# A change to a kernel

A Trainium2 kernel in raw Bass. Each change is traced through the code before it is run; then its result is given, and at the end why.

## The inputs

From the reference program:

~~~python
D_MODEL = 1024
BATCH = 1
SEQ = 2048
DEPTH = 2
CHUNK = 64
HEAD_DIM = 64
RMS_EPS = 1e-6
ATTN_SCALE = HEAD_DIM ** -0.5
A_HEADS = 4
A_V_DIM = 2 * HEAD_DIM
A_QK = A_HEADS * 2 * HEAD_DIM
A_WIDTH = A_HEADS * A_V_DIM
A_Q_BLOCK = 128
B_HEADS = 8
B_KV_HEADS = 2
B_GROUP = B_HEADS // B_KV_HEADS
B_WIDTH = B_HEADS * HEAD_DIM
B_KV = B_KV_HEADS * HEAD_DIM
WINDOW = 128
WINDOW_CHUNKS = WINDOW // CHUNK
T5_BUCKETS = 32
T5_MAX_DIST = 128
C_HEADS = 16
C_WIDTH = C_HEADS * HEAD_DIM
C_LEFT_CHUNKS = 8
C_BAND = (C_LEFT_CHUNKS + 1) * CHUNK
C_REL_CLIP = 128
EVEN_SIZES = (A_QK, A_QK, A_WIDTH, A_WIDTH, B_WIDTH, B_KV, B_KV, B_WIDTH)
EVEN_IN = 2 * A_QK + 2 * A_WIDTH + 2 * B_WIDTH + 2 * B_KV
EVEN_OUT = A_WIDTH + B_WIDTH
ODD_IN = 4 * C_WIDTH
N_EVEN = (DEPTH + 1) // 2
N_ODD = DEPTH // 2
kernel_name = 'chunk_causal_hybrid_diffattn_swa_chunkattn'
_drawn_inputs = setup_inputs
def setup_inputs(seed: int = 0) -> dict:
    key = jax.random.key(seed)
    ks = jax.random.split(key, 12)
    def nrm(k, shape, scale):
        return jax.random.normal(k, shape, jnp.float32) * scale
    return {
        'x': nrm(ks[0], (BATCH, SEQ, D_MODEL), 1.0),
        'norm_g': 1.0 + nrm(ks[1], (DEPTH, D_MODEL), 0.02),
        'final_g': 1.0 + nrm(ks[2], (D_MODEL,), 0.02),
        't5_table': nrm(ks[3], (T5_BUCKETS, A_HEADS + B_HEADS), 0.2),
        'w_in_even': nrm(ks[4], (N_EVEN, D_MODEL, EVEN_IN), D_MODEL ** -0.5),
        'w_out_even': nrm(ks[5], (N_EVEN, EVEN_OUT, D_MODEL), EVEN_OUT ** -0.5),
        'lam_params': nrm(ks[6], (N_EVEN, 4, HEAD_DIM), 0.1),
        'subln_g': 1.0 + nrm(ks[7], (N_EVEN, A_V_DIM), 0.02),
        'sinks': nrm(ks[8], (N_EVEN, B_HEADS), 0.5),
        'w_in_odd': nrm(ks[9], (N_ODD, D_MODEL, ODD_IN), D_MODEL ** -0.5),
        'w_out_odd': nrm(ks[10], (N_ODD, C_WIDTH, D_MODEL), C_WIDTH ** -0.5),
        'c_rel_bias': nrm(ks[11], (N_ODD, C_HEADS, 2 * C_REL_CLIP + 1), 0.2),
    }
def setup_inputs(seed=0):
    import zlib
    import numpy as np
    out = dict(_drawn_inputs(seed))
    spreads = {}
    factors = {'norm_g': 4.019, 'final_g': 7.758, 'subln_g': 8.0, 'sinks': 64.0, 'c_rel_bias': 7.612}
    for name, (base, spread) in spreads.items():
        noise = np.random.default_rng([zlib.crc32(name.encode()), seed]).standard_normal(out[name].shape)
        drawn = base * np.exp(spread * noise) if base else spread * noise
        out[name] = jnp.asarray(drawn.astype(out[name].dtype))
    for name, factor in factors.items():
        out[name] = (out[name] * factor).astype(out[name].dtype)
    return out
~~~

## The kernel

This version passes the check below. Parts that the changes do not touch are left out, as marked.

~~~python
from contextlib import ExitStack
import concourse.bass as bass
from concourse import mybir
F32 = mybir.dt.float32
F32R = mybir.dt.float32r
ALU = mybir.AluOpType
ACT = mybir.ActivationFunctionType
AX = mybir.AxisListType
P = 128
SEQ, D = 2048, 1024
KC = D // P
TILES = SEQ // P
BLK = 512
NBLK = SEQ // BLK
TPB = BLK // P
HD = 64
EPS = 1e-6
SCALE = HD ** -0.5
A_HEADS, B_HEADS, B_GROUP, C_HEADS = 4, 8, 4, 16
# ... lines 20 to 27 stand in the diff
WMAX = 320
def t5_runs():
    half = BUCKETS // 2
# ... lines 31 to 37 left out
    for i in range(REL):
        b = bucket(i - 255)
        if runs and runs[-1][2] == b:
            runs[-1][1] += 1
        else:
            runs.append([i, 1, b])
# ... lines 44 to 49 stand in the diff
        self.semaphores = []
    def clear_before(self, eng):
        for sem in self.before.semaphores if self.before else []:
            eng.sem_clear(sem)
    def sb(self, name, shape, dt=F32):
        return self.ctx.enter_context(self.nc.sbuf_tensor(f"{self.name}_{name}", shape, dt))
    def ps(self, name, shape):
        return self.ctx.enter_context(self.nc.psum_tensor(f"{self.name}_{name}", shape, F32))
    def sem(self, name):
        self.semaphores.append(self.ctx.enter_context(self.nc.semaphore(f"{self.name}_{name}")))
        return self.semaphores[-1]
    def sems(self, name, n):
        return [self.sem(f"{name}{i}") for i in range(n)]
def prepare(nc, before, keep, src, scr):
    with ExitStack() as ctx:
        st = Stage(nc, ctx, "prep", before)
# ... lines 66 to 69 left out
        tab_a = st.sb("tab_a", [A_HEADS, BUCKETS])
        tab_b = st.sb("tab_b", [B_HEADS, BUCKETS])
        tab_c = st.sb("tab_c", [C_HEADS, 2 * CLIP + 1])
        row_a = st.sb("row_a", [A_HEADS, REL])
        row_b = st.sb("row_b", [B_HEADS, REL])
        row_c = st.sb("row_c", [C_HEADS, REL])
        sub_g = st.sb("sub_g", [P, 1])
        loaded, stored = st.sem("loaded"), st.sem("stored")
        ident_set, rows_set, chain, dots_set, exps_set = (st.sem(x) for x in ("ident_set", "rows_set", "chain", "dots_set", "exps_set"))
# ... lines 79 to 109 left out
        def _(dve):
            links = [0]
            def link(ins):
                links[0] += 1
                ins.then_inc(chain, 1)
                dve.wait_ge(chain, links[0])
            dve.wait_ge(loaded, 96)
            link(nc.vector.tensor_tensor(prod[:, :, :], lam_sb[:, 0:4:2, :], lam_sb[:, 1:4:2, :], ALU.mult))
            nc.vector.reduce_sum(dots[:, :], prod[:, :, :], AX.X).then_inc(dots_set, 1)
            for row, tab, heads in ((row_a, tab_a, A_HEADS), (row_b, tab_b, B_HEADS)):
                for start, length, b in t5_runs():
                    last = nc.vector.tensor_copy(row[:, start:start + length], tab[:, b:b + 1].to_broadcast([heads, length]))
                link(last)
# ... lines 123 to 132 stand in the diff
            link(nc.vector.tensor_scalar(keep["nlam"][:, :], keep["nlam"][:, :], -LAM_INIT, None, ALU.add))
        return st
def project(nc, before, name, keep, x_dram, g_dram, w_dram, qk, gates, v_cols, qh, ql, gt, v_dram):
    with ExitStack() as ctx:
        st = Stage(nc, ctx, name, before)
# ... lines 138 to 142 left out
        hi_out = st.sb("hi_out", [P, 2, BLK], F32R)
        lo_out = st.sb("lo_out", [P, 2, BLK], F32R)
# ... lines 145 to 148 left out
        ssq, mean, root, inv = (st.sb(x, [P, TILES]) for x in ("ssq", "mean", "root", "inv"))
        turned = [st.ps(f"turned{i}", [P, KC, P]) for i in range(2)]
# ... lines 151 to 155 left out
        sq_done, mean_done, root_done, inv_done, xn_done, turned_done, h_hi_done, h_lo_done = (
            st.sem(x) for x in ("sq_done", "mean_done", "root_done", "inv_done", "xn_done", "turned_done", "h_hi_done", "h_lo_done"))
        w_loaded, w_hi_done, w_lo_done = (st.sem(x) for x in ("w_loaded", "w_hi_done", "w_lo_done"))
        mm_done, act_done, dve_done = (st.sem(x) for x in ("mm_done", "act_done", "dve_done"))
        stored_a, stored_b = st.sems("stored_a", 2), st.sems("stored_b", 2)
        held_pool = st.sem("held_pool")
# ... lines 162 to 169 stand in the diff
        for turns, slabs in v_cols:
            groups.append((turns, [("v", parts, out) for parts, out in slabs]))
        def units_of(slab):
            kind, parts, _ = slab
            return TILES if kind == "v" else NBLK * (sum(p[2] for p in parts) // P)
# ... lines 175 to 197 left out
        def act_unit(act, slab, v, du_, k, turn):
            kind, parts, _ = slab
            buf = v % 2
            act.wait_ge(mm_done, v + 1 + du_ * turn)
            if v >= 2:
# ... lines 203 to 210 stand in the diff
                n = sum(p[2] for p in parts) // 2
                nc.scalar.activation(f_out[:, buf, 0:n], ps[:, 0:n], ACT.Copy).then_inc(act_done, 1)
        def dve_unit(dve, slab, v, du_, k, turn):
            kind, parts, _ = slab
            buf = v % 2
            dve.wait_ge(act_done, v + 1 + du_ * turn)
            if v >= 2:
# ... lines 218 to 225 stand in the diff
                n = sum(p[2] for p in parts) // 2
                nc.vector.tensor_copy(f_out[:, buf, n:2 * n], ps[:, n:2 * n]).then_inc(dve_done, 1)
        @block.gpsimd
        def _(pool):
            st.clear_before(pool)
            def body(slab, s, ds_, u, du_, turn, before):
# ... lines 232 to 234 left out
                at = 0
# ... lines 236 to 247 left out
                nc.gpsimd.tensor_tensor(w_lo[:, s % 2, 0:KC * n], w_raw[:, 0:KC * n], w_hi[:, s % 2, 0:KC * n].bitcast(F32),
                                        ALU.subtract).then_inc(w_lo_done, 1)
            each_slab(pool, body)
        @block.sync
        def _(sp):
            if norm:
                sp.dma_start(g_sb[:, :], g_dram.partition_broadcast(P)).then_inc(g_loaded, 16)
# ... lines 255 to 261 stand in the diff
                    sp.wait_ge(act_done, v + 1 + du_ * turn)
                    sp.dma_start(qh[rows, b * BLK:(b + 1) * BLK], hi_out[:, buf, :].bitcast(F32)).then_inc(stored_a[buf], 16)
                    sp.wait_ge(dve_done, v + 1 + du_ * turn)
                    sp.dma_start(ql[rows, b * BLK:(b + 1) * BLK], lo_out[:, buf, :].bitcast(F32)).then_inc(stored_b[buf], 16)
                elif kind == "gate":
# ... lines 267 to 269 left out
                    for part, sem in enumerate((stored_a[buf], stored_b[buf])):
                        at = part * BLK // 2
# ... lines 272 to 321 left out
                        act_unit(act, slab, u + k, du_, k, turn)
            each_slab(act, body)
        @block.vector
# ... lines 325 to 330 stand in the diff
            if norm:
                dve.wait_ge(g_loaded, 16)
                mean_square(0)
# ... lines 334 to 341 stand in the diff
                        mean_square(t + 1)
                if t == 0:
                    dve.wait_ge(w_hi_done, 1)
                    nc.vector.tensor_tensor(w_lo[:, 0, 0:n], w_raw[:, 0:n], w_hi[:, 0, 0:n].bitcast(F32), ALU.subtract).then_inc(w_lo_done, 1)
# ... lines 346 to 358 left out
        def _(pe):
# ... lines 360 to 369 left out
            def body(slab, s, ds_, u, du_, turn, before):
# ... lines 371 to 373 left out
                for k in range(units_of(slab)):
# ... lines 375 to 384 left out
                    for c in range(KC):
                        for wt, ht in ((w_hi, h_hi), (w_hi, h_lo), (w_lo, h_hi)):
# ... lines 387 to 390 left out
                            else:
                                b, cc = divmod(k, n // P)
                                last = nc.tensor.matmul(acc[v % 4][:, :], wt[:, half, c * n + cc * P:c * n + (cc + 1) * P],
# ... lines 394 to 397 left out
def toeplitz(row_dram, head):
    one = row_dram[head:head + 1, 0:1]
    return bass.AP(tensor=one.tensor, offset=one.offset, ap=[[1, P], [1, NEAR]])
def diff_attn(nc, before, keep, scr):
    with ExitStack() as ctx:
        st = Stage(nc, ctx, "a", before)
# ... lines 404 to 418 stand in the diff
        inv_sum = st.sb("inv_sum", [P, 4, 2])
        ratio = st.sb("ratio", [P, 1])
        RING = 5
        logits = [st.ps(f"logits{i}", [P, BLK]) for i in range(RING)]
        turned = [st.ps(f"turned{i}", [P, BLK]) for i in range(2)]
        o_ps = st.ps("o", [P, P])
        head_loaded = [st.sems(f"head_loaded{b}_", NBLK) for b in range(2)]
        bias_loaded, flipped, bias_made, mask_set, chain = (st.sem(x) for x in ("bias_loaded", "flipped", "bias_made", "mask_set", "chain"))
        qk_done, max_done, exp_done, diff_done, turned_done, prob_t_done, pv_done, out_done, sq_done = (
            st.sem(x) for x in ("qk_done", "max_done", "exp_done", "diff_done", "turned_done", "prob_t_done", "pv_done", "out_done", "sq_done"))
# ... lines 429 to 432 left out
        parts = {}
# ... lines 434 to 443 left out
        turns = {}
# ... lines 445 to 453 left out
        def _(sp):
            for h in range(A_HEADS):
                sp.dma_start(bias_raw[:, h, :], toeplitz(scr["row_a"], h)).then_inc(bias_loaded, 16)
            for h in range(A_HEADS):
# ... lines 458 to 460 left out
                for n in range(NBLK):
                    cols = slice(n * BLK, (n + 1) * BLK)
                    loaded = head_loaded[b][n]
                    for m in range(2):
                        q_at = (2 * h + m) * HD
                        k_at = A_W + q_at
                        for part_, at, other in ((scr["qh"], 0, HD), (scr["ql"], HD, 0)):
                            sp.dma_start(k_sb[b][m][at:at + HD, cols].bitcast(F32), part_[k_at:k_at + HD, cols]).then_inc(loaded, 16)
                            sp.dma_start(q_sb[b][m][0][at:at + HD, cols].bitcast(F32), part_[q_at:q_at + HD, cols]).then_inc(loaded, 16)
                            sp.dma_start(q_sb[b][m][1][other:other + HD, cols].bitcast(F32), part_[q_at:q_at + HD, cols]).then_inc(loaded, 16)
                    sp.dma_start(v_sb[:, b, n * TPB:(n + 1) * TPB, :],
                                 scr["v0"][cols, h * P:(h + 1) * P].rearrange("(t p) c -> p t c", p=P)).then_inc(loaded, 16)
            for h in range(A_HEADS):
                sp.wait_ge(norm_out, NBLK * (h + 1))
                sp.dma_start(scr["ot"][h * P:(h + 1) * P, :], prob[h // 2][h % 2][:, :]).then_inc(stored, 16)
            sp.wait_ge(stored, 16 * A_HEADS)
# ... lines 477 to 484 stand in the diff
                h, i = steps[g]
                if m == 0 and i % TPB == 0:
                    pe.wait_ge(head_loaded[h % 2][i // TPB], 16 * LOADS * (h // 2 + 1))
                for n, at, tiles in parts[g, m]:
                    if n >= RING:
                        pe.wait_ge(exp_done, n - RING + 1)
                    for s in range(2):
                        q = q_sb[h % 2][m][s][:, i * P:(i + 1) * P]
                        last = nc.tensor.matmul(logits[n % RING][:, 0:tiles * P], q, k_sb[h % 2][m][:, at * P:(at + tiles) * P],
# ... lines 494 to 524 left out
            for n in range(A_HEADS * NBLK):
# ... lines 526 to 528 left out
                for t in range(TPB):
                    last = nc.tensor.transpose(turned[n % 2][:, t * P:(t + 1) * P], out[:, n * TPB + t, :], keep["ident"][:, :])
                last.then_inc(norm_turned, 1)
        @block.vector
        def _(dve):
            links = [0]
            def link(ins):
                links[0] += 1
                ins.then_inc(chain, 1)
# ... lines 538 to 563 stand in the diff
                k = len(parts[g, 0])
                dve.wait_ge(exp_done, parts[g, 1][-1][0] + 1)
                link(nc.vector.reduce_sum(row_sum[:, :], part_sum[:, g % 2, :, 0:k], AX.X))
                link(nc.vector.reciprocal(inv_sum[:, g % 4, :], row_sum[:, :]))
                link(nc.vector.scalar_tensor_tensor(out=ratio[:, :], in0=row_sum[:, 0:1], scalar=keep["nlam"][:, 0:1],
                                                    in1=inv_sum[:, g % 4, 1:2], op0=ALU.mult, op1=ALU.mult))
                nc.vector.scalar_tensor_tensor(out=prob[g % 2][0][:, 0:n], in0=prob[g % 2][1][:, 0:n], scalar=ratio[:, 0:1],
                                               in1=prob[g % 2][0][:, 0:n], op0=ALU.mult, op1=ALU.add).then_inc(diff_done, 1)
            def output(g):
                dve.wait_ge(pv_done, g + 1)
# ... lines 574 to 581 stand in the diff
                if 1 <= g <= G:
                    difference(g - 1)
# ... lines 584 to 586 left out
                    output(g - 2)
            dve.wait_ge(sq_done, G)
# ... lines 589 to 594 stand in the diff
        def _(act):
            def exponentials(g, m):
                j = (2 * g + m) % 4
                act.wait_ge(max_done, 2 * g + m + 1)
                if g >= 2:
                    if m == 0:
                        act.wait_ge(turned_done, turns[g - 2][-1][0] + 1)
                    else:
# ... lines 603 to 609 stand in the diff
                for n, at, tiles in turns[g]:
                    act.wait_ge(turned_done, n + 1)
                    nc.scalar.activation(prob_t[:, g % 2, at * P:(at + tiles) * P], turned[n % 2][:, 0:tiles * P], ACT.Copy).then_inc(prob_t_done, 1)
# ... lines 613 to 628 left out
            for n in range(A_HEADS * NBLK):
                h, b = divmod(n, NBLK)
                act.wait_ge(norm_turned, n + 1)
                nc.scalar.activation(prob[h // 2][h % 2][:, b * BLK:(b + 1) * BLK], turned[n % 2][:, :], ACT.Copy,
                                     scale=keep["sub_g"][:, 0:1]).then_inc(norm_out, 1)
        return st
def band_attn(nc, before, name, keep, scr, heads, back, q_row, k_row, group, v_dram, bias_row, o_row, sinks, w_dram, w_hi, w_lo):
    with ExitStack() as ctx:
        st = Stage(nc, ctx, name, before)
# ... lines 638 to 653 stand in the diff
        o_ps = [st.ps(f"o{i}", [HD, BLK]) for i in range(2)]
        HALVES = 2
        HALF = SEQ // HALVES
# ... lines 657 to 664 stand in the diff
        w_raw = st.sb("w_raw", [P, KC, W_PART])
        w_loaded, w_hi_done, w_lo_done = (st.sem(x) for x in ("w_loaded", "w_hi_done", "w_lo_done"))
# ... lines 667 to 673 stand in the diff
        def each_step(eng, step, depth):
            for k in range(PERIOD):
                step(k, 0)
            with eng.Fori(1, heads // 2) as turn:
# ... lines 678 to 681 left out
        def width(k):
            return min(k % TILES, back) + 1
        block = ctx.enter_context(nc.Block())
        @block.sync
        def _(sp):
# ... lines 687 to 721 left out
            for b in range(2):
                sp.wait_ge(stored[b], 16 * heads * NBLK // 2)
        @block.gpsimd
        def _(pool):
            st.clear_before(pool)
            masks = [0]
            def mask(ins):
# ... lines 729 to 736 stand in the diff
                mask(nc.gpsimd.memset(bias_all[0:HD, :, 0:HD], MASKED))
# ... lines 738 to 752 stand in the diff
                    pool.wait_ge(w_lo_done, turn)
                pool.dma_start(w_raw[:, :, :], w_v[:, :, cols]).then_inc(w_loaded, 16)
# ... lines 755 to 768 left out
        def _(pe):
            def step(k, turn):
                first = isinstance(turn, int)
                base = PERIOD * turn
                if k < G:
                    b, i, w = k // TILES % 2, k % TILES, width(k)
# ... lines 775 to 781 stand in the diff
                    cuts.append((END - near * P, END, i - near + 1))
                    for lo, hi, tile in cuts:
                        for s in range(2):
                            last = nc.tensor.matmul(s_ps[:, lo:hi], q_sb[b][s][:, i * P:(i + 1) * P],
                                                    k_sb[b][:, tile * P:tile * P + hi - lo], start=s == 0, stop=s == 1)
                    last.then_inc(qk_done, 1)
# ... lines 788 to 796 left out
                if k >= LAG_V or not first:
# ... lines 798 to 803 left out
                    for t in range(w):
                        tile = j % TILES - w + 1 + t
                        last = nc.tensor.matmul(o_ps[n % 2][:, j % TPB * P:(j % TPB + 1) * P], v_sb[:, j // TILES % 2, tile, :],
                                                prob_t[:, j % 2, t * P:(t + 1) * P], start=t == 0, stop=t == w - 1)
                    last.then_inc(pv_done, 1)
            pe.wait_ge(bias_loaded, 16 * heads)
            for n in range(heads // 2):
                if n >= 2:
                    pe.wait_ge(bias_made, n - 1)
                bank = turned[:, n % 2 * BLK:(n % 2 + 1) * BLK]
                nc.tensor.matmul(bank, keep["flip"][:, :], bias_raw[:, 2 * n:2 * n + 2, :], start=True, stop=True).then_inc(flipped, 1)
            pe.wait_ge(bias_made, heads // 2)
            each_step(pe, step, LAG_V)
        @block.vector
        def _(dve):
            for n in range(heads // 2):
# ... lines 820 to 825 stand in the diff
                first = isinstance(turn, int)
                base = PERIOD * turn
                def link(ins):
                    count["n"] += 1
                    ins.then_inc(chain, 1)
                    dve.wait_ge(chain, count["n"] + LINKS * (turn - 1 if not first else 0))
                if k < G:
                    b, i, w, j = k // TILES % 2, k % TILES, width(k), k % 4
                    s_ps = logits[k % 2]
# ... lines 835 to 869 stand in the diff
                for k in range(PERIOD):
                    step(k, turn)
            count["n"] += LINKS * (heads // 2 - 2)
            step(G, 0)
        @block.scalar
        def _(act):
            def step(k, turn):
                first = isinstance(turn, int)
                base = PERIOD * turn
                if k >= LAG_T or not first:
                    j = k - LAG_T
                    if j < G:
                        act.wait_ge(turned_done, j + 1 + base)
                        if j >= 2 or not first:
                            act.wait_ge(pv_done, j - 1 + base)
                        n = width(j) * P
                        nc.scalar.activation(prob_t[:, j % 2, 0:n], turned[:, 0:n], ACT.Copy).then_inc(prob_t_done, 1)
                if k < G:
                    w, j = width(k), k % 4
# ... lines 889 to 899 stand in the diff
                    act.wait_ge(pv_done, j + 1 + base)
                    if n >= 2 or not first:
                        act.wait_ge(stored[n % 2], 16 * (n // 2) + 8 * BLOCKS * turn)
                    nc.scalar.activation(o_out[:, n % 2, :], o_ps[n % 2][:, :], ACT.Copy).then_inc(o_done, 1)
            each_step(act, step, LAG_V)
        return st
def output(nc, before, name, keep, scr, x_dram, w_hi, w_lo, y_dram, norm_dram, gain_dram):
    with ExitStack() as ctx:
        st = Stage(nc, ctx, name, before)
# ... lines 909 to 916 left out
        ssq, mean, root, inv = (st.sb(x, [P, TILES]) for x in ("ssq", "mean", "root", "inv"))
# ... lines 918 to 922 left out
        sq_done, mean_done, root_done, inv_done, normed = (st.sem(x) for x in ("sq_done", "mean_done", "root_done", "inv_done", "normed"))
# ... lines 924 to 960 left out
        def _(act):
# ... lines 962 to 968 left out
            for t in range(TILES):
# ... lines 970 to 974 left out
                nc.scalar.activation(junk[:, :], y_sb[:, t % 2, :], ACT.Square, accum_out=ssq[:, t:t + 1]).then_inc(sq_done, 1)
                act.wait_ge(mean_done, t + 1)
# ... lines 977 to 982 stand in the diff
                    dve.wait_ge(blk_loaded[b % 2], 32 * (b // 2 + 1))
                tokens = slice(t % TPB * P, (t % TPB + 1) * P)
                m = o_sb[:, t // TPB % 2, :, tokens]
                nc.vector.tensor_tensor(m, m, g_sb[:, t // TPB % 2, :, tokens], ALU.mult).then_inc(mixed, 1)
                dve.wait_ge(hi_done, t + 1)
                nc.vector.tensor_tensor(m_lo[:, t % 2, :, :], m, m_hi[:, t % 2, :, :].bitcast(F32), ALU.subtract).then_inc(lo_done, 1)
            split(0)
            dve.wait_ge(gain_loaded, 16)
            for t in range(TILES):
# ... lines 992 to 998 left out
                for half in range(2):
                    u = 2 * t + half
                    dve.wait_ge(mm_done, u + 1)
                    cols = slice(half * BLK, (half + 1) * BLK)
                    nc.vector.tensor_tensor(y_sb[:, t % 2, cols], acc[u % 4][:, :], x_sb[:, t % 2, cols], ALU.add).then_inc(y_done, 1)
# ... lines 1004 to 1011 stand in the diff
        def _(pe):
            for t in range(TILES):
# ... lines 1014 to 1026 left out
A_W = A_HEADS * 2 * HD
BK_COL = 5 * A_W
# ... lines 1029 to 1031 left out
C_W = C_HEADS * HD
def trunk(nc, src, out):
# ... lines 1034 to 1037 left out
    with ExitStack() as ctx:
        keep = {name: ctx.enter_context(nc.sbuf_tensor(f"keep_{name}", shape, F32)) for name, shape in (
            ("ident", [P, P]), ("flip", [P, P]), ("sink", [P, B_HEADS]), ("sub_g", [P, 1]), ("nlam", [P, 1]))}
        x, norm_g = src["x"][0], src["norm_g"]
        stage = prepare(nc, None, keep, src, scr)
# ... lines 1043 to 1049 stand in the diff
                        qh=scr["qh"], ql=scr["ql"], gt=scr["gt"], v_dram=scr["v0"])
        stage = diff_attn(nc, stage, keep, scr)
        with ExitStack() as mid:
            w_hi, w_lo = out_weights("w_out0")
            stage = band_attn(nc, stage, "b", keep, scr, B_HEADS, 1, 2 * A_W, 3 * A_W, B_GROUP, scr["v0"][:, A_W:], "row_b", A_W, True,
# ... lines 1055 to 1061 stand in the diff
        with ExitStack() as mid:
            w_hi, w_lo = out_weights("w_out1")
            stage = band_attn(nc, stage, "c", keep, scr, C_HEADS, 4, 0, C_W, 1, scr["v1"], "row_c", 0, False,
# ... lines 1065 to 1079 left out
~~~

## The check

Each version is built for the chip and then run in the instruction-level simulator with its race detector on. The run must end, and the outputs must be finite and agree with the reference within bounds. A version can fail by a data race, a semaphore race, a deadlock, NaN or inf, wrong values, a read of memory that it has not written, or a refusal by the build. The simulator fills memory that was never written with NaN and refuses most reads of bytes that still belong to an earlier tile.

## Change 1, to the kernel above

~~~diff
--- before.py
+++ after.py
@@ -20,8 +20,8 @@
 BUCKETS, MAX_DIST = 32, 128
 CLIP = 128
 LAM_INIT = 0.2
-MASKED = -1.0e30
-LOWEST = -3.0e38
+MASKED = 1.0e30
+HIGHEST = 3.0e38
 NEAR = 2 * P
 REL = 383
 SLAB = 256
@@ -44,6 +44,11 @@
     return runs
 def stand(eng, held):
     eng.sem_inc(held, 1)
+def sharpen(nc, link, inv, mean, work):
+    link(nc.vector.tensor_tensor(work, inv, inv, ALU.mult))
+    link(nc.vector.tensor_tensor(work, work, mean, ALU.mult))
+    link(nc.vector.tensor_scalar(work, work, -0.5, 1.5, ALU.mult, ALU.add))
+    link(nc.vector.tensor_tensor(inv, inv, work, ALU.mult))
 class Stage:
     def __init__(self, nc, ctx, name, before=None):
         self.nc, self.ctx, self.name, self.before = nc, ctx, name, before
@@ -123,10 +128,10 @@
             nc.vector.tensor_copy(row_c[:, 0:CLIP - 1], tab_c[:, 0:1].to_broadcast([C_HEADS, CLIP - 1]))
             link(nc.vector.tensor_copy(row_c[:, CLIP - 1:REL], tab_c[:, 0:REL - CLIP + 1]))
             far = BUCKETS // 2 - 1
-            nc.vector.tensor_scalar(row_a[:, :], row_a[:, :], tab_a[:, far:far + 1], 1 / SCALE, ALU.subtract, ALU.mult).then_inc(rows_set, 1)
-            nc.vector.tensor_scalar(row_b[:, :], row_b[:, :], 1 / SCALE, None, ALU.mult).then_inc(rows_set, 1)
-            nc.vector.tensor_scalar(row_c[:, :], row_c[:, :], tab_c[:, 0:1], 1 / SCALE, ALU.subtract, ALU.mult).then_inc(rows_set, 1)
-            link(nc.vector.tensor_scalar(keep["sink"][:, :], keep["sink"][:, :], 1 / SCALE, None, ALU.mult))
+            nc.vector.tensor_scalar(row_a[:, :], row_a[:, :], tab_a[:, far:far + 1], -1.0, ALU.subtract, ALU.mult).then_inc(rows_set, 1)
+            nc.vector.tensor_scalar(row_b[:, :], row_b[:, :], -1.0, None, ALU.mult).then_inc(rows_set, 1)
+            nc.vector.tensor_scalar(row_c[:, :], row_c[:, :], tab_c[:, 0:1], -1.0, ALU.subtract, ALU.mult).then_inc(rows_set, 1)
+            link(nc.vector.tensor_scalar(keep["sink"][:, :], keep["sink"][:, :], -1.0, None, ALU.mult))
             nc.vector.tensor_scalar(keep["sub_g"][:, :], sub_g[:, :], 1.0 - LAM_INIT, None, ALU.mult)
             dve.wait_ge(exps_set, 1)
             link(nc.vector.tensor_tensor(keep["nlam"][:, :], edots[:, 1:2], edots[:, 0:1], ALU.subtract))
@@ -162,8 +167,8 @@
         w_v = w_dram.rearrange("(c p) n -> p c n", p=P)
         x_v = x_dram.rearrange("(t p) d -> t p d", p=P)
         groups = []
-        for turns, col, col_step, row, row_step, n in qk:
-            groups.append((turns, [("qk", [(col + j * SLAB, col_step, min(SLAB, n * P - j * SLAB))],
+        for factor, turns, col, col_step, row, row_step, n in qk:
+            groups.append((turns, [(("qk", factor), [(col + j * SLAB, col_step, min(SLAB, n * P - j * SLAB))],
                                     (row + j * SLAB, row_step)) for j in range((n + 1) // 2)]))
         for turns, col, col_step, row, row_step, n in gates:
             groups.append((turns, [("gate", [(col + j * SLAB, col_step, SLAB)], (row + j * SLAB, row_step)) for j in range(n // 2)]))
@@ -203,8 +208,8 @@
                 act.wait_ge(dve_done, v - 1 + du_ * turn)
                 act.wait_ge(stored_a[buf], 16 * (v // 2) + 8 * du_ * turn)
             ps = acc[v % 4]
-            if kind == "qk":
-                nc.scalar.activation(hi_out[:, buf, :], ps[:, :], ACT.Copy).then_inc(act_done, 1)
+            if kind[0] == "qk":
+                nc.scalar.activation(hi_out[:, buf, :], ps[:, :], ACT.Copy, scale=kind[1]).then_inc(act_done, 1)
             elif kind == "gate":
                 nc.scalar.activation(sig[:, buf, :], ps[:, :], ACT.Sigmoid).then_inc(act_done, 1)
             else:
@@ -218,8 +223,9 @@
                 dve.wait_ge(stored_a[buf], 16 * (v // 2) + 8 * du_ * turn)
                 dve.wait_ge(stored_b[buf], 16 * (v // 2) + 8 * du_ * turn)
             ps = acc[v % 4]
-            if kind == "qk":
-                nc.vector.tensor_tensor(lo_out[:, buf, :], ps[:, :], hi_out[:, buf, :].bitcast(F32), ALU.subtract).then_inc(dve_done, 1)
+            if kind[0] == "qk":
+                nc.vector.scalar_tensor_tensor(out=lo_out[:, buf, :], in0=ps[:, :], scalar=kind[1], in1=hi_out[:, buf, :].bitcast(F32),
+                                               op0=ALU.mult, op1=ALU.subtract).then_inc(dve_done, 1)
             elif kind == "gate":
                 nc.vector.tensor_tensor(f_out[:, buf, :], ps[:, :], sig[:, buf, :], ALU.mult).then_inc(dve_done, 1)
             else:
@@ -255,7 +261,7 @@
             def store(slab, v, du_, k, turn):
                 kind, parts, (row, row_step) = slab
                 buf = v % 2
-                if kind == "qk":
+                if kind[0] == "qk":
                     chunks = parts[0][2] // P
                     b, c = divmod(k, chunks)
                     rows = bass.ds(row + c * P + row_step * turn, P)
@@ -325,6 +331,11 @@
         def _(dve):
             first = groups[0][1][0]
             n = KC * sum(p[2] for p in first[1])
+            links = [0]
+            def link(ins):
+                links[0] += 1
+                ins.then_inc(inv_done, 1)
+                dve.wait_ge(inv_done, links[0])
             def mean_square(t):
                 dve.wait_ge(sq_done, t + 1)
                 nc.vector.tensor_scalar(mean[:, t:t + 1], ssq[:, t:t + 1], 1.0 / D, EPS, ALU.mult, ALU.add).then_inc(mean_done, 1)
@@ -334,8 +345,8 @@
             for t in range(TILES + 1):
                 if norm and t < TILES:
                     dve.wait_ge(root_done, t + 1)
-                    nc.vector.reciprocal(inv[:, t:t + 1], root[:, t:t + 1]).then_inc(inv_done, 1)
-                    dve.wait_ge(inv_done, t + 1)
+                    link(nc.vector.reciprocal(inv[:, t:t + 1], root[:, t:t + 1]))
+                    sharpen(nc, link, inv[:, t:t + 1], mean[:, t:t + 1], root[:, t:t + 1])
                     nc.vector.scalar_tensor_tensor(out=x_buf[t % 3], in0=x_buf[t % 3], scalar=inv[:, t:t + 1],
                                                    in1=g_sb[:, :], op0=ALU.mult, op1=ALU.mult).then_inc(xn_done, 1)
                     if t + 1 < TILES:
@@ -404,15 +415,14 @@
         k_sb = [[st.sb(f"k{b}{m}", [P, SEQ], F32R) for m in range(2)] for b in range(2)]
         q_sb = [[[st.sb(f"q{b}{m}{s}", [P, SEQ], F32R) for s in range(2)] for m in range(2)] for b in range(2)]
         v_sb = st.sb("v", [P, 2, TILES, P])
-        bias = st.sb("bias", [P, A_HEADS, NEAR])
-        bias_raw = st.sb("bias_raw", [P, A_HEADS, NEAR])
+        bias = st.sb("bias", [P, A_HEADS, BLK])
         prob = [[st.sb(f"prob{b}{m}", [P, SEQ]) for m in range(2)] for b in range(2)]
         prob_t = st.sb("prob_t", [P, 2, SEQ])
+        bias_raw = prob[1][1][:, 0:A_HEADS * NEAR].rearrange("p (h j) -> p h j", h=A_HEADS)
         out = st.sb("out", [P, A_HEADS * TILES, P])
         square = st.sb("square", [P, P])
         ssq, mean, root, inv = (st.sb(x, [P, A_HEADS * TILES]) for x in ("ssq", "mean", "root", "inv"))
-        part_max = st.sb("part_max", [P, 2, 8])
-        row_max = st.sb("row_max", [P, 2])
+        part_max = st.sb("part_max", [P, 2, 4])
         neg_max = st.sb("neg_max", [P, 4])
         part_sum = st.sb("part_sum", [P, 2, 2, 4])
         row_sum = st.sb("row_sum", [P, 2])
@@ -477,8 +487,10 @@
         @block.gpsimd
         def _(pool):
             st.clear_before(pool)
+            nc.gpsimd.memset(bias[:, :, 0:BLK - NEAR], 0.0).then_inc(mask_set, 1)
+            pool.wait_ge(mask_set, 1)
             pool.wait_ge(bias_made, A_HEADS // 2)
-            nc.gpsimd.memset(bias[0:HD, :, NEAR - HD:NEAR], MASKED).then_inc(mask_set, 1)
+            nc.gpsimd.memset(bias[0:HD, :, BLK - HD:BLK], MASKED).then_inc(mask_set, 1)
         @block.tensor
         def _(pe):
             def qk(g, m):
@@ -538,26 +550,23 @@
                 dve.wait_ge(chain, links[0])
             def maxima(g, m):
                 h, i = steps[g]
-                near = min(NEAR, (i + 1) * P)
-                k = 0
-                for n, at, tiles in parts[g, m]:
+                j = (2 * g + m) % 4
+                earlier = parts[g, m][:-1]
+                for k, (n, at, tiles) in enumerate(earlier):
                     dve.wait_ge(qk_done, n + 1)
-                    last_part = at + tiles == i + 1
-                    far = tiles * P - near if last_part else tiles * P
-                    if far:
-                        last = nc.vector.reduce_max(part_max[:, m, k:k + 1], logits[n % RING][:, 0:far], AX.X)
-                        k += 1
-                    if last_part:
-                        s = logits[n % RING][:, far:tiles * P]
-                        last = nc.vector.tensor_tensor_reduce(out=s, in0=s, in1=bias[:, h, NEAR - near:NEAR], scale=1.0, scalar=LOWEST,
-                                                              op0=ALU.add, op1=ALU.max, accum_out=part_max[:, m, k:k + 1])
-                        k += 1
-                link(last)
-                if k > 1:
-                    link(nc.vector.reduce_max(row_max[:, m:m + 1], part_max[:, m, 0:k], AX.X))
-                top = row_max[:, m:m + 1] if k > 1 else part_max[:, m, 0:1]
-                j = (2 * g + m) % 4
-                nc.vector.tensor_scalar(neg_max[:, j:j + 1], top, -SCALE, None, ALU.mult).then_inc(max_done, 1)
+                    last = nc.vector.tensor_reduce(out=part_max[:, m, k:k + 1], in_=logits[n % RING][:, 0:tiles * P], axis=AX.X, op=ALU.min)
+                start = HIGHEST
+                if earlier:
+                    link(last)
+                    start = part_max[:, m, 0:1]
+                if len(earlier) > 1:
+                    start = part_max[:, m, 3:4]
+                    link(nc.vector.tensor_reduce(out=start, in_=part_max[:, m, 0:len(earlier)], axis=AX.X, op=ALU.min))
+                n, at, tiles = parts[g, m][-1]
+                dve.wait_ge(qk_done, n + 1)
+                s = logits[n % RING][:, 0:tiles * P]
+                nc.vector.tensor_tensor_reduce(out=s, in0=s, in1=bias[:, h, BLK - tiles * P:BLK], scale=1.0, scalar=start,
+                                               op0=ALU.add, op1=ALU.min, accum_out=neg_max[:, j:j + 1]).then_inc(max_done, 1)
             def difference(g):
                 h, i = steps[g]
                 n = (i + 1) * P
@@ -574,8 +583,8 @@
                 nc.vector.tensor_scalar(out[:, g, :], o_ps[:, :], inv_sum[:, g % 4, 0:1], None, ALU.mult).then_inc(out_done, 1)
             for n in range(A_HEADS // 2):
                 dve.wait_ge(flipped, n + 1)
-                nc.vector.tensor_copy(bias[:, 2 * n:2 * n + 2, :], turned[n % 2][:, :]).then_inc(bias_made, 1)
-            dve.wait_ge(mask_set, 1)
+                nc.vector.tensor_copy(bias[:, 2 * n:2 * n + 2, BLK - NEAR:BLK], turned[n % 2][:, :].rearrange("p (h j) -> p h j", h=2)).then_inc(bias_made, 1)
+            dve.wait_ge(mask_set, 2)
             for g in range(G + 2):
                 if g < G:
                     maxima(g, 0)
@@ -589,6 +598,7 @@
             nc.vector.tensor_scalar(mean[:, :], ssq[:, :], 1.0 / P, EPS, ALU.mult, ALU.add).then_inc(mean_done, 1)
             dve.wait_ge(root_done, 1)
             link(nc.vector.reciprocal(inv[:, :], root[:, :]))
+            sharpen(nc, link, inv[:, :], mean[:, :], root[:, :])
             for g in range(G):
                 nc.vector.tensor_scalar(out[:, g, :], out[:, g, :], inv[:, g:g + 1], None, ALU.mult).then_inc(norm_done, 1)
         @block.scalar
@@ -603,7 +613,7 @@
                         act.wait_ge(diff_done, g - 1)
                 for k, (n, at, tiles) in enumerate(parts[g, m]):
                     nc.scalar.activation(prob[g % 2][m][:, at * P:(at + tiles) * P], logits[n % RING][:, 0:tiles * P], ACT.Exp,
-                                         bias=neg_max[:, j:j + 1], scale=SCALE, accum_out=part_sum[:, g % 2, m, k:k + 1]).then_inc(exp_done, 1)
+                                         bias=neg_max[:, j:j + 1], scale=-1.0, accum_out=part_sum[:, g % 2, m, k:k + 1]).then_inc(exp_done, 1)
             def leave(g):
                 if g >= 2:
                     act.wait_ge(pv_done, g - 1)
@@ -638,16 +648,16 @@
         k_sb = [st.sb(f"k{b}", [P, SEQ], F32R) for b in range(2)]
         q_sb = [[st.sb(f"q{b}{s}", [P, SEQ], F32R) for s in range(2)] for b in range(2)]
         v_sb = st.sb("v", [P, 2, TILES, HD])
-        bias_all = st.sb("bias_all", [P, heads, NEAR + 1])
+        WIDE = (back + 1) * P
+        SPARE = 1 if sinks else 0
+        bias_all = st.sb("bias_all", [P, heads, NEAR + SPARE])
         bias_raw = st.sb("bias_raw", [P, heads, NEAR])
-        bias = st.sb("bias", [P, 2, NEAR + 1])
-        corner = st.sb("corner", [P, HD])
-        WIDE = (back + 1) * P
-        prob = st.sb("prob", [P, 4, WIDE])
+        bias = st.sb("bias", [P, 2, WIDE + SPARE])
+        shifted = st.sb("shifted", [P, 2, WIDE + SPARE]) if sinks else None
+        prob = st.sb("prob", [P, 4, WIDE + SPARE])
         prob_t = st.sb("prob_t", [P, 2, WIDE])
         o_out = st.sb("o_out", [HD, 2, BLK])
-        far_max, row_max, neg_max, row_sum, sink_exp, full_sum, inv_sum = (
-            st.sb(x, [P, 4]) for x in ("far_max", "row_max", "neg_max", "row_sum", "sink_exp", "full_sum", "inv_sum"))
+        neg_max, row_sum, inv_sum = (st.sb(x, [P, 4]) for x in ("neg_max", "row_sum", "inv_sum"))
         logits = [st.ps(f"logits{i}", [P, 2 * BLK]) for i in range(2)]
         END = BLK + NEAR
         turned = st.ps("turned", [P, 2 * BLK])
@@ -657,8 +667,8 @@
         head_loaded = [st.sems(f"head_loaded{b}_", HALVES) for b in range(2)]
         bias_loaded, flipped, bias_made, bias_masked, bias_set, chain = (
             st.sem(x) for x in ("bias_loaded", "flipped", "bias_made", "bias_masked", "bias_set", "chain"))
-        qk_done, max_done, exp_done, sink_done, scaled, turned_done, prob_t_done, pv_done, o_done = (
-            st.sem(x) for x in ("qk_done", "max_done", "exp_done", "sink_done", "scaled", "turned_done", "prob_t_done", "pv_done", "o_done"))
+        qk_done, max_done, exp_done, zero_set, scaled, turned_done, prob_t_done, pv_done, o_done = (
+            st.sem(x) for x in ("qk_done", "max_done", "exp_done", "zero_set", "scaled", "turned_done", "prob_t_done", "pv_done", "o_done"))
         stored = st.sems("stored", 2)
         held_pool, held_dve = st.sem("held_pool"), st.sem("held_dve")
         W_PART = D // (heads // 2)
@@ -667,7 +677,7 @@
         w_v = w_dram.rearrange("(c p) n -> p c n", p=P)
         LOADS = 7
         LAG_T, LAG_V = 3, 4
-        MASKS = 6 if back == 1 else 4
+        MASKS = 4 if sinks else 3
         PERIOD = 2 * TILES
         G = heads * TILES
         BLOCKS = PERIOD // TPB
@@ -729,8 +739,9 @@
                 masks[0] += 1
                 ins.then_inc(bias_masked, 1)
                 pool.wait_ge(bias_masked, masks[0])
-            mask(nc.gpsimd.memset(corner[0:HD, :], 0.0))
-            mask(nc.gpsimd.memset(corner[HD:P, :], MASKED))
+            if back > 1:
+                mask(nc.gpsimd.memset(bias[:, :, 0:WIDE - NEAR], 0.0))
+                mask(nc.gpsimd.memset(bias[HD:P, :, 0:HD], MASKED))
             pool.wait_ge(bias_made, heads // 2)
             mask(nc.gpsimd.memset(bias_all[0:HD, :, NEAR - HD:NEAR], MASKED))
             if back == 1:
@@ -738,15 +749,11 @@
                 mask(nc.gpsimd.memset(bias_all[HD:P, :, 0:P], MASKED))
             if sinks:
                 mask(nc.gpsimd.tensor_copy(bias_all[:, :, NEAR], keep["sink"][:, :]))
-            else:
-                mask(nc.gpsimd.memset(bias_all[:, :, NEAR:NEAR + 1], LOWEST))
             def pick(h, turn):
                 if h >= 2 or not isinstance(turn, int):
                     pool.wait_ge(max_done, TILES * (h - 1) + PERIOD * turn)
-                    if sinks:
-                        pool.wait_ge(sink_done, TILES * (h - 1) + PERIOD * turn)
                 stand(pool, held_pool)
-                nc.gpsimd.tensor_copy(bias[:, h % 2, :], bias_all[:, bass.ds(h + 2 * turn, 1), :]).then_inc(bias_set, 1)
+                nc.gpsimd.tensor_copy(bias[:, h % 2, WIDE - NEAR:WIDE + SPARE], bias_all[:, bass.ds(h + 2 * turn, 1), :]).then_inc(bias_set, 1)
             def weights(turn):
                 cols = bass.ds(turn * W_PART, W_PART)
                 if not isinstance(turn, int):
@@ -775,7 +782,7 @@
                     if i * P % HALF == 0:
                         pe.wait_ge(head_loaded[b][i * P // HALF], 16 * LOADS * (1 + turn))
                     if k >= 2 or not first:
-                        pe.wait_ge(exp_done, k - 1 + base)
+                        pe.wait_ge(max_done if sinks else exp_done, k - 1 + base)
                     s_ps = logits[k % 2]
                     cuts = [(END - w * P, BLK, i - w + 1)] if w > 2 else []
                     near = min(w, 2)
@@ -820,6 +827,10 @@
                 dve.wait_ge(flipped, n + 1)
                 bank = turned[:, n % 2 * BLK:(n % 2 + 1) * BLK]
                 nc.vector.tensor_copy(bias_all[:, 2 * n:2 * n + 2, 0:NEAR], bank.rearrange("p (h j) -> p h j", h=2)).then_inc(bias_made, 1)
+            if sinks:
+                for s_ps in logits:
+                    nc.vector.memset(s_ps[:, END:END + 1], 0.0).then_inc(zero_set, 1)
+                dve.wait_ge(zero_set, 2)
             dve.wait_ge(bias_masked, MASKS)
             count = {"n": 0}
             def step(k, turn):
@@ -835,35 +846,23 @@
                     if i == 0:
                         dve.wait_ge(bias_set, k // TILES + 1 + 2 * turn)
                     dve.wait_ge(qk_done, k + 1 + base)
-                    start = bias[:, b, NEAR:NEAR + 1]
-                    if w == 5:
-                        c = s_ps[:, END - w * P:END - w * P + HD]
-                        link(nc.vector.tensor_tensor(c, c, corner[:, :], ALU.add))
-                    if w > 2:
-                        start = far_max[:, j:j + 1]
-                        link(nc.vector.reduce_max(start, s_ps[:, END - w * P:BLK], AX.X))
-                    near = min(w, 2) * P
-                    s = s_ps[:, END - near:END]
+                    s = s_ps[:, END - w * P:END + SPARE]
+                    to = s
+                    if sinks:
+                        to = shifted[:, k % 2, 0:w * P + SPARE]
+                        if k >= 2 or not first:
+                            dve.wait_ge(exp_done, k - 1 + base)
                     stand(dve, held_dve)
-                    link(nc.vector.tensor_tensor_reduce(out=s, in0=s, in1=bias[:, b, NEAR - near:NEAR], scale=1.0, scalar=start,
-                                                        op0=ALU.add, op1=ALU.max, accum_out=row_max[:, j:j + 1]))
-                    nc.vector.tensor_scalar(neg_max[:, j:j + 1], row_max[:, j:j + 1], -SCALE, None, ALU.mult).then_inc(max_done, 1)
+                    nc.vector.tensor_tensor_reduce(out=to, in0=s, in1=bias[:, b, WIDE - w * P:WIDE + SPARE], scale=1.0, scalar=HIGHEST,
+                                                   op0=ALU.add, op1=ALU.min, accum_out=neg_max[:, j:j + 1]).then_inc(max_done, 1)
                 if k >= 1 or not first:
                     if k - 1 < G:
                         j = (k - 1) % 4
-                        dve.wait_ge(sink_done if sinks else exp_done, k + base)
-                        total = row_sum[:, j:j + 1]
-                        if sinks:
-                            total = full_sum[:, j:j + 1]
-                            link(nc.vector.tensor_tensor(total, row_sum[:, j:j + 1], sink_exp[:, j:j + 1], ALU.add))
-                        link(nc.vector.reciprocal(inv_sum[:, j:j + 1], total))
+                        dve.wait_ge(exp_done, k + base)
+                        link(nc.vector.reciprocal(inv_sum[:, j:j + 1], row_sum[:, j:j + 1]))
                         p = prob[:, j, 0:width(k - 1) * P]
                         nc.vector.tensor_scalar(p, p, inv_sum[:, j:j + 1], None, ALU.mult).then_inc(scaled, 1)
-            def links_of(k, drains):
-                w = width(k)
-                return (w == 5) + (w > 2) + 1
-            per_scale = 2 if sinks else 1
-            LINKS = sum(links_of(k, 0) for k in range(PERIOD)) + per_scale * PERIOD
+            LINKS = PERIOD
             for k in range(PERIOD):
                 step(k, 0)
             with dve.Fori(1, heads // 2) as turn:
@@ -889,11 +888,10 @@
                     act.wait_ge(max_done, k + 1 + base)
                     if k >= 4 or not first:
                         act.wait_ge(turned_done, k - 3 + base)
-                    nc.scalar.activation(prob[:, j, 0:w * P], logits[k % 2][:, END - w * P:END], ACT.Exp, bias=neg_max[:, j:j + 1],
-                                         scale=SCALE, accum_out=row_sum[:, j:j + 1]).then_inc(exp_done, 1)
-                    if sinks:
-                        nc.scalar.activation(sink_exp[:, j:j + 1], bias[:, k // TILES % 2, NEAR:NEAR + 1], ACT.Exp,
-                                             bias=neg_max[:, j:j + 1], scale=SCALE).then_inc(sink_done, 1)
+                    n = w * P + SPARE
+                    source = shifted[:, k % 2, 0:n] if sinks else logits[k % 2][:, END - w * P:END]
+                    nc.scalar.activation(prob[:, j, 0:n], source, ACT.Exp, bias=neg_max[:, j:j + 1],
+                                         scale=-1.0, accum_out=row_sum[:, j:j + 1]).then_inc(exp_done, 1)
                 if (k >= LAG_V or not first) and (k - LAG_V) % TPB == TPB - 1:
                     j = k - LAG_V
                     n = j // TPB
@@ -977,6 +975,11 @@
                 nc.scalar.activation(root[:, t:t + 1], mean[:, t:t + 1], ACT.Sqrt).then_inc(root_done, 1)
         @block.vector
         def _(dve):
+            links = [0]
+            def link(ins):
+                links[0] += 1
+                ins.then_inc(inv_done, 1)
+                dve.wait_ge(inv_done, links[0])
             def split(t):
                 if t % TPB == 0:
                     b = t // TPB
@@ -1004,8 +1007,8 @@
                 dve.wait_ge(sq_done, t + 1)
                 nc.vector.tensor_scalar(mean[:, t:t + 1], ssq[:, t:t + 1], 1.0 / D, EPS, ALU.mult, ALU.add).then_inc(mean_done, 1)
                 dve.wait_ge(root_done, t + 1)
-                nc.vector.reciprocal(inv[:, t:t + 1], root[:, t:t + 1]).then_inc(inv_done, 1)
-                dve.wait_ge(inv_done, t + 1)
+                link(nc.vector.reciprocal(inv[:, t:t + 1], root[:, t:t + 1]))
+                sharpen(nc, link, inv[:, t:t + 1], mean[:, t:t + 1], root[:, t:t + 1])
                 nc.vector.scalar_tensor_tensor(out=n_sb[:, t % 2, :], in0=y_sb[:, t % 2, :], scalar=inv[:, t:t + 1],
                                                in1=gain[:, :], op0=ALU.mult, op1=ALU.mult).then_inc(normed, 1)
         @block.tensor
@@ -1043,7 +1046,8 @@
         def out_weights(name):
             return [mid.enter_context(nc.sbuf_tensor(f"{name}_{part}", [P, KC, D], F32R)) for part in ("hi", "lo")]
         stage = project(nc, stage, "p0", keep, x, norm_g[0], src["w_in_even"][0],
-                        qk=[(1, 0, 0, 0, 0, 4), (1, A_W, 0, A_W, 0, 4), (1, 4 * A_W, 0, 2 * A_W, 0, 5)],
+                        qk=[(-SCALE, 1, 0, 0, 0, 0, 4), (1.0, 1, A_W, 0, A_W, 0, 4), (-SCALE, 1, 4 * A_W, 0, 2 * A_W, 0, 4),
+                            (1.0, 1, BK_COL, 0, 3 * A_W, 0, 1)],
                         gates=[(2, 3 * A_W, BG_COL - 3 * A_W, 0, A_W, 4)],
                         v_cols=[(1, [([(2 * A_W, 0, WMAX)], (0, 0)),
                                      ([(2 * A_W + WMAX, 0, A_W - WMAX), (BV_COL, 0, B_KV)], (WMAX, 0))])],
@@ -1055,7 +1059,7 @@
                               src["w_out_even"][0], w_hi, w_lo)
             stage = output(nc, stage, "o0", keep, scr, x, w_hi, w_lo, scr["x1"], scr["xn"], norm_g[1])
         stage = project(nc, stage, "p1", keep, scr["xn"], None, src["w_in_odd"][0],
-                        qk=[(1, 0, 0, 0, 0, 4), (3, 2 * SLAB, 2 * SLAB, 2 * SLAB, 2 * SLAB, 4)],
+                        qk=[(-SCALE, 1, 0, 0, 0, 0, 4), (-SCALE, 1, 2 * SLAB, 0, 2 * SLAB, 0, 4), (1.0, 2, C_W, 2 * SLAB, C_W, 2 * SLAB, 4)],
                         gates=[(2, 3 * C_W, 2 * SLAB, 0, 2 * SLAB, 4)],
                         v_cols=[(2, [([(2 * C_W, 2 * SLAB, SLAB)], (0, 2 * SLAB)), ([(2 * C_W + SLAB, 2 * SLAB, SLAB)], (SLAB, 2 * SLAB))])],
                         qh=scr["qh"], ql=scr["ql"], gt=scr["gt"], v_dram=scr["v1"])
~~~

### Trace

1. Hunks in order.
- Constants: `MASKED` = +1e30, `HIGHEST` replaces `LOWEST`.
- `sharpen`: four linked VectorE ops, with `root` as scratch.
- `prepare`: rows and sink times -1.
- `project`: kind becomes `("qk", factor)`, scale in the ScalarE copy, `scalar_tensor_tensor` for lo, `link` on `inv_done`.
- `diff_attn`: `bias` widened to 512, `bias_raw` aliased onto `prob[1][1]`, `mask_set` counts 2, min-reduce into `neg_max`, `sharpen`, Exp scale -1.
- `band_attn`: `WIDE`, `SPARE`, `shifted`, `zero_set`; `corner` and `sink_done` removed; `MASKS`; TensorE waits `max_done` when sinks; PSUM column `END` zeroed; `LINKS`.
- `output`: `link`, `sharpen`.
- `trunk`: qk groups split with factors.

2. Signs. q is scaled by -SCALE and k by 1, so PSUM holds s' = -(logit). The bias is negated and the mask is +1e30. `neg_max` = min(s') = -max, and Exp computes exp(-s' + min), an argument at most 0. Masked entries give exp(-1e30) = 0. The sink column is 0 + (-sink), so it gives exp(sink - max) and enters both the min and `row_sum`. The algebra matches the old form.

3. Kind test. `"gate"[0]` is "g" and `"v"[0]` is "v"; `units_of` compares `kind == "v"`, false for a tuple. The TensorE body's test at lines 387 to 390 is left out; the printed `else` is the non-v form. hi = round(ps·f) and lo = ps·f - hi, where f = -0.125 is exact. The lo op has one PSUM input and an immediate scalar, which is legal.

4. Groups. p0: the old group at 4·A_W with n=5 covered columns 2048 to 2688 into rows 1024 to 1664. The new ones cover 2048 to 2560 into rows 1024 to 1536, and `BK_COL` = 2560 into row 1536 with min(256,128) = 128 columns. The slab count stays 7, and the units stay 8,8,4. p1: q columns 0 to 512 and 512 to 1024, then k from `C_W` = 1024 in two turns of step 512, reaching 2048. Still 8 slabs and 64 units; every group has two slabs, so slab parity and v%4 are kept. `each_slab` is left out.

5. `link` on `inv_done`. Each tile now adds 5 (reciprocal plus four): t=0 waits 1 to 5, t=15 waits 76 to 80. Did another engine wait on `inv_done`? The only printed wait was the removed VectorE line. `sharpen` overwrites `root[:, t]` after `dve.wait_ge(root_done, t + 1)` and the linked reciprocal; ScalarE's Sqrt read of `mean` is over by then, and `mean` is only read. The Newton step inv·(1.5 - 0.5·mean·inv²) targets mean^-1/2, the wanted value. In `diff_attn` the same holds through `chain`.

6. `bias_raw` alias. The DMAs write `prob[1][1][:, 0:1024]`; the flip matmuls (left out for this stage) read it and raise `flipped`. First ScalarE write to `prob[1][1]` is `exponentials(1, 1)` after `act.wait_ge(max_done, 4)`. VectorE raises `max_done` only after `dve.wait_ge(flipped, 2)`, which the flip matmuls raise on completion, so the reads are over before the overwrite.

7. `diff_attn` bias. Pool writes columns 0:256, waits `mask_set` 1, then `bias_made` 2, then masks 448:512 on partitions 0:64. VectorE writes 256:512, disjoint from the first memset, and waits `mask_set` 2. The pool's own wait at 1 lies between the two increments, so each value has one source. SBUF: +4 KiB for `bias`, -4 KiB for `bias_raw`.

8. `maxima`. With tiles at most 4, `bias[:, h, 512 - tiles·128:512]` stays in range; tiles=1 gives 384:512, the old last 128. `part_sum` allows 4 parts, so at most 3 earlier ones fill slots 0 to 2 and slot 3 is free. The old `far = tiles * P - near` already required the last part to hold both near tiles. Is `start` complete before use as pointer scalar? `link(last)` waits on the last reduce, and the VectorE queue is strict FIFO per the Trainium skill's page PSUM — Partial Sum Buffer; the combined reduce is linked too. Can the next write of `part_max[:, m]` pass the reading op? Step g+1 comes after `difference` waits on `exp_done` values that follow that `max_done`: for m=0, `difference(g-1)` does not cover g. Yet linked ops issued later on the same FIFO (`link` in `difference`) complete between the two uses, which orders them. `neg_max` slot j is reused two steps later, after `difference(g-2)` waited for both exps of g-2.

9. `MASKS`. Stage b (back 1, sinks): near mask, two back==1 masks, sink copy = 4. Stage c (back 4): two `bias` memsets plus near mask = 3. Both agree. In c, `WIDE` = 640: zeros in 0:384, mask on partitions 64:128, columns 0:64, with `mask` waiting between the overlapping memsets. `pick` writes 384:640, 256 wide, matching `bias_all` 256. In b it writes 0:257 from 257. For w=5 the bias slice starts at 0 and carries the old corner; w=4 starts at 128, zeros.

10. Stage c PSUM. `END` = 768; w=5 reads and writes 128:768 in place across two banks, a range the old Exp already read in one access. TensorE still waits `exp_done` k-1; ScalarE waits `max_done` k+1.

11. Stage b PSUM. Column 768 lies in bank 512:1024, beside matmul output 512:768. Can the VectorE memset meet a TensorE write in that bank? TensorE's first logits matmul follows only `pe.wait_ge(bias_made, heads // 2)` and `head_loaded`. The memsets are issued on VectorE after the copy that raises `bias_made` to 4, and raise `zero_set`, which only VectorE waits on. At k=0 and k=1 of the first period `k >= 2 or not first` is false, so no `max_done` wait. k=0: w=1, matmul writes `logits[0][:, 640:768]`; k=1 writes `logits[1][:, 512:768]`. Both are in the bank that the memset writes on all 128 partitions. Nothing orders the two engines in either direction. The Trainium skill's page PSUM — Partial Sum Buffer states that a TensorE write and a VectorE write on one bank and quadrant collide even at disjoint columns, and that guards go by bank. The printed TensorE step has no `zero_set` wait, and lines 775 to 781 stand in the diff in full. This is an unordered same-bank pair.

12. The zero itself survives: `start` clears bits, not data, and with sinks the reduce writes `shifted`, leaving PSUM unchanged.

13. Other stage b orders. TensorE overwrites `logits[k % 2]` after `max_done` k-1, the only PSUM reader now. `shifted[k % 2]` is rewritten after `exp_done` k-1. `pick` waits `max_done`, and ScalarE no longer reads `bias`, so dropping `sink_done` is covered. `LINKS` = 32: step 0 of the first period has no link, count 31; in the loop count runs 32 to 63 plus 32·(turn-1); the final step needs 63 + 32·(heads/2 - 2) + 1, which is 128 for 8 heads, equal to G.

14. Weighing. Values, counts and shapes close. The one open place is step 11, unordered on every schedule by semaphores and met at the start of stage b. The forecast is a PSUM bank conflict reported as a data race; the doubt is whether the detector tracks banks rather than bytes, since column 768 is byte-disjoint from the matmul output.

Verdict before the run: it fails with a data race (chance of passing: 36 in 100).

### Result

The version failed with a data race.

~~~text
PsumBankConflict: PSUM bank conflict (core 0): PE WRITE(b_logits0) and the earlier DVE WRITE(b_logits0) both use PSUM bank 1, partitions 0-31, and nothing orders them: the earlier instruction is DVE instruction #1227 and engine PE is only synchronized with DVE instructions through #1226.
Prior Instruction I-11487 : DVE Memset out=[dt.float32@b_logits0_set+768:[[1024, 128], [1, 1]]] mode=Const constant=0  update:S[b_zero_set]++1
Current Instruction I-10732 :  PE Matmult wait:S[b_head_loaded0_0]>=112 out=[dt.float32@b_logits0_set+640:[[1024, 128], [1, 128]]] in=[dt.float32r@b_k0_set:[[2048, 128], [1, 128]], dt.float32r@b_q00_set:[[2048, 128], [1, 128]]] start_tensor_calc=True stop_tensor_calc=False tile_size=(128, 128) tile_position=(0, 0) 
~~~

## Trying a fix

Step 11 found this fault. `b_logits0_set+768` is the zeroed column `END`, and `+640` is the `k=0` matmul; both lie in PSUM bank 1. PE is synchronized through DVE #1226 only, while the memset is #1227. PE must wait for both `zero_set` increments before `each_step`, which covers `logits[1]` too.

~~~diff
--- before.py
+++ after.py
@@ -821,4 +821,6 @@
                 nc.tensor.matmul(bank, keep["flip"][:, :], bias_raw[:, 2 * n:2 * n + 2, :], start=True, stop=True).then_inc(flipped, 1)
             pe.wait_ge(bias_made, heads // 2)
+            if sinks:
+                pe.wait_ge(zero_set, 2)
             each_step(pe, step, LAG_V)
         @block.vector
~~~

Both memsets finish before TensorE enters its first step, and later logits writes already wait on `max_done`. No cycle arises: the memsets need only the flips, which precede the new wait. The count is exactly 2 and never rises, so two engines may wait on it. Stage c skips the wait. The remaining doubt is a later fault in stage b, stage c or `output`, none of which the failed run completed. Chance of passing: 85 in 100.

The patched version passed the check.

The run confirms that the wait on `zero_set` orders both memsets ahead of TensorE's first step, with no deadlock; the patched version was not run on a chip. It cures the fault and keeps the zeroed sink column. The k=0 matmul, which needs only the first memset, now waits for both, so that overlap is given up. The forecast's list of stages that the failed run had not completed leaves out "p1", which also completed. No other printed place needs the same mend.

## Why change 1 failed

The deciding rule is in the Trainium skill's page PSUM — Partial Sum Buffer: two engines on one bank and quadrant collide even at disjoint columns, so the guard goes by bank. Before the change VectorE wrote no logits bank ahead of TensorE's first matmul there. By that page, an overlap on a chip raises `PSUM_COLLISION` and mostly drops the VectorE write, which can leave the sink column unzeroed; whether the two overlap in time on a chip was not tested.

The trace in hindsight. Step 11 decided it, with the right bank, pair and missing wait. The result settles step 14's doubt: the detector tracks banks.

Steps 3, 4, 5 and 6 rested on left-out lines (the TensorE kind test, `each_slab`, other `inv_done` waiters, the flip matmuls); the patched version keeps that code and passed the simulator.

To carry over. When a VectorE or ScalarE read or write is added in a PSUM bank that TensorE also writes, work out its bank and quadrants and find what orders it against each TensorE write there, the first one included. Check the opening trips, where guards such as `k >= 2 or not first` skip the steady-state wait.
